# A change to a kernel

A Trainium2 kernel in raw Bass. Each change is traced through the code before it is run; then its result is given, and at the end why.

## The inputs

From the reference program:

~~~python
D_MODEL = 1024
BATCH = 1
SEQ = 256
DEPTH = 1
GRID_W = 64
CTX_LEN = 256
N_MIXERS = 4
N_MOD = 6
EPS = 1e-6
FFN_HIDDEN = -(-8 * D_MODEL // (3 * 256)) * 256
GLA_HEADS = 4
GLA_QK = D_MODEL // 2
GLA_VD = D_MODEL
GLA_DK = GLA_QK // GLA_HEADS
GLA_DV = GLA_VD // GLA_HEADS
GLA_RANK = 16
GLA_GATE_NORM = 16.0
GLA_CHUNK = 64
GLA_IN = 2 * GLA_QK + GLA_VD + D_MODEL + 2 * GLA_RANK
HY_SHORT = 3
HY_BANDS = 16
HY_EMB = 1 + 2 * HY_BANDS
HY_FILTER_DIM = 64
HY_DECAY_TARGET = 1e-2
HY_FAST_DECAY = 0.3
HY_SLOW_DECAY = 1.5
ML_HEADS = 4
ML_INNER = 2 * D_MODEL
ML_DH = ML_INNER // ML_HEADS
ML_BLOCK = 4
ML_NBLOCKS = ML_INNER // ML_BLOCK
ML_CONV = 3
ML_CHUNK = 64
S5_GROUP = 16
S5_GROUPS = D_MODEL // S5_GROUP
S5_STATE = 64
S5_DT_MIN = 1e-3
S5_DT_MAX = 1e-1
N_GLA = (DEPTH + 3) // N_MIXERS
N_HY = (DEPTH + 2) // N_MIXERS
N_ML = (DEPTH + 1) // N_MIXERS
N_S5 = DEPTH // N_MIXERS
CHUNK = 64
A_HEADS = 8
A_DK = 128
A_DV = 128
A_CONV = 4
A_W = A_HEADS * A_DV
B_HEADS = 16
def setup_inputs(seed=0):
    out = dict(first_inputs(seed))
    for name, value in second_inputs(seed + 1).items():
        if name != "x":
            out[name + "_2"] = value
    return out
def setup_inputs(seed=0):
    import zlib
    import numpy as np
    out = dict(_drawn_inputs(seed))
    spreads = {}
    factors = {'gla_norm_g': 5.529,
     'b_ada_2': 3.086,
     'b_gate_2': 8.0,
     'a_log_2': 5.908,
     'norm_a_2': 8.0,
     'rel_bias_2': 5.005,
     'ln1_b_2': 2.781,
     'b_conv_ffn_2': 7.932,
     'ln2_b_2': 2.849}
    for name, (base, spread) in spreads.items():
        noise = np.random.default_rng([zlib.crc32(name.encode()), seed]).standard_normal(out[name].shape)
        drawn = base * np.exp(spread * noise) if base else spread * noise
        out[name] = jnp.asarray(drawn.astype(out[name].dtype))
    for name, factor in factors.items():
        out[name] = (out[name] * factor).astype(out[name].dtype)
    return out
~~~

## The kernel

This version passes the check below. Parts that the changes do not touch are left out, as marked.

~~~python
from contextlib import ExitStack
import concourse.bass as bass
from concourse import mybir
import numpy as np
F32 = mybir.dt.float32
F32R = mybir.dt.float32r
I32 = mybir.dt.int32
ALU = mybir.AluOpType
ACT = mybir.ActivationFunctionType
AX_X = mybir.AxisListType.X
P = 128
D = 1024
KT = D // P
T = 256
# ... lines 15 to 19 left out
GH, GDK, GDV = 4, 128, 256
DH, DDK = 8, 128
BH, BDH = 16, 64
REL = 320
# ... lines 24 to 26 left out
RAW, PARTS, TURNS = 6, 4, 4
LAYERS = [("mod_first", "R", 8), ("gla_k", "S", 2), ("gla_q", "S", 2), ("gla_r", "S", 4),
# ... lines 29 to 35 left out
def plan_stream():
    laid, first, stream, count_of = [], {}, [], {"S": 0, "R": 0, "A": 0}
    turn = 0
    for layer, pattern, count in LAYERS:
        first[layer] = (count_of["S"], turn)
        for n in range(count):
            for kind in pattern:
                if kind == "R":
                    laid.append((kind, n // 2 + 4 * (n % 2)))
                else:
                    laid.append((kind, LAID[layer] + n if kind == "S" and layer in LAID else count_of[kind]))
                stream.append((kind, count_of[kind]))
                count_of[kind] += 1
# ... lines 49 to 56 stand in the diff
           ("ln2_g_2", 8), ("ln2_b_2", 8), ("conv_ffn_2", 132), ("b_conv_ffn_2", 44)]
COL, NCOL = {}, 0
for _name, _n in COLUMNS:
    COL[_name] = NCOL
    NCOL += _n
CONSTANTS, GLA_CONSTANTS, ALL_CONSTANTS = 10, 16, 56
# ... lines 63 to 66 left out
ADDED = [p for p, name in enumerate(SOLVE) if name in ("T2", "T4", "T8", "W")]
# ... lines 68 to 74 left out
for _i in range(8):
    FILL.update({("pair", _i): 70 + 4 * _i, ("rest", _i): 72 + 4 * _i})
FILL.update({("a", 1): 104, ("a", 2): 108, ("a", 3): 112, "ended": 112})
def tended(step):
# ... lines 79 to 87 left out
    return FILL[order[order.index(step) - 1]]
def two_blocks(nc, panels, x, ctx_x, columns, c_rows, w_glr, w_gate, w_beta_a, head_rows, rel_bias, out):
    _, first, stream, halves = plan_stream()
    row_of = {entry: n for n, entry in enumerate(stream)}
    place = {entry: u for u, entry in enumerate(halves)}
    with ExitStack() as ctx:
        def sb(name, shape, dt=F32, scope=ctx):
            return scope.enter_context(nc.sbuf_tensor(name, shape, dt))
        signals = {}
        def S(name):
            if name not in signals:
                signals[name] = ctx.enter_context(nc.semaphore(name))
            return signals[name]
        PB = ctx.enter_context(nc.psum_tensor("panel_banks", [P, TURNS, 512], F32))
        MB = ctx.enter_context(nc.psum_tensor("work_banks", [P, 4, 512], F32))
# ... lines 103 to 105 left out
        xt = sb("x_t", [P, KT, T])
# ... lines 107 to 111 left out
        modc = sb("mod_cols", [P, 48, 2])
        mod2 = sb("mod2_cols", [P, 48])
        sc_a = sb("scale_a", [P, 2, 8])
        gcol = sb("gate_cols", [P, 8])
        rs = sb("rs", [P, 512])
        eps = sb("eps", [P, 4])
        m16t, m16, d32, d64, ident64 = (rs[:, n * 64:n * 64 + 64] for n in range(5))
        dec = sb("g_decay", [P, 8, 4])
        ends = sb("g_ends", [P, 8])
        above = rs[:, T:T + P]
        below = rs[:, T + P:T + 2 * P]
        mod_flat = modc[:].rearrange("p a b -> p (a b)")
# ... lines 124 to 129 left out
        with ExitStack() as scope:
            hhi = sb("act_hi", [P, 16, T], F32R, scope)
            hlo = sb("act_lo", [P, 16, T], F32R, scope)
# ... lines 133 to 136 left out
        def arena(name, size, scope):
            tensor, at = sb(name, [P, size], F32, scope), [0]
            def take(*shape, at_=None):
                n = int(np.prod(shape))
                start = at[0] if at_ is None else at_
                if at_ is None:
                    at[0] += n
# ... lines 144 to 150 left out
            take.at = at
            return take
        WORK = 25600
        with ExitStack() as scope:
# ... lines 155 to 160 left out
            g_a = take(GH, 4, T, at_=take.at[0] - 4096)
            e_at = take.at[0]
# ... lines 163 to 168 left out
            s_at = take.at[0]
# ... lines 170 to 175 left out
            xc = take(KT, T, at_=e_at + 2048)
            sq1 = take(KT, 2 * T, at_=e_at + 4096)
            mod_rows = take(8, 256, at_=GH * T)
            cpad = take(KT, 32, at_=0)
            group_sum = ends[:, 0:2]
            h1 = take(KT, 2 * T, at_=s_at)
# ... lines 182 to 197 left out
        with ExitStack() as scope:
            take = arena("mix_work", WORK, scope)
            m_at = take.at[0]
# ... lines 201 to 210 left out
            t_at = take.at[0]
# ... lines 212 to 225 left out
            bv = take(2, D, at_=m_at + 2048)
            bx = take(BH, T, at_=m_at + 8192)
            bp = take(4, 384, at_=m_at + 12288)
            bpt = take(4, 384, at_=m_at)
            bst = take(4, 8, at_=m_at + 13824)
            ga = take(16, T, at_=m_at + 14336)
# ... lines 232 to 237 stand in the diff
        def _(sp):
            for u, (loaded, n, part) in enumerate(halves):
                if u >= RAW:
                    kind, i, h = halves[u - RAW]
                    if kind != "R":
                        sp.wait_ge(S(RELEASE[kind]), 2 * i + h + 1)
# ... lines 244 to 246 left out
                sp.dma_start(raw[:, u % RAW], panels[row_of[loaded, n]][:, part * HALF:part * HALF + HALF])\
# ... lines 248 to 253 left out
        def _(pool):
# ... lines 255 to 267 left out
            step(pool.memset(cpad, 0.0))
# ... lines 269 to 280 left out
                            keep(v, ALU.is_ge, -(size // 2), [[-size, 64 // size], [0, size]], 1)
                            keep(v, ALU.is_ge, size // 2 - 1, [[0, 64 // size], [-1, size]], 0)
            step(pool.memset(twice_diag[:], 1.0))
            keep(twice_diag[:], ALU.not_equal, 0, [[-1, P]], 1, 2.0)
            step(pool.memset(eps[:, 0:1], EPS_RMS))
            step(pool.memset(eps[:, 1:2], EPS_LN))
# ... lines 287 to 301 stand in the diff
            step(pool.memset(above, 1.0))
            keep(above, ALU.is_ge, -1, [[-1, P]], 1)
            step(pool.memset(below, 1.0))
            keep(below, ALU.is_ge, -1, [[1, P]], -1)
            assert made[0] == GLA_CONSTANTS, made[0]
# ... lines 307 to 313 left out
            for n, b in enumerate((0, 2)):
# ... lines 315 to 321 left out
        def _(pe):
            split = [0]
            turn = [0]
            def parts_of(j, k):
                s = (2 * j + k // 4) % PARTS
                return whi[:, s], wlo[:, s]
            def open_half(j, h):
                pe.wait_ge(S("parts_ready"), 2 * j + h + 1)
            def take_turn():
                t = turn[0]
                turn[0] += 1
                if t >= TURNS:
                    pe.wait_ge(S("panel_evacuated"), t - TURNS + 1)
                return t % TURNS
            def three_pass(out_, weights, moving, start, stop):
                (a_hi, a_lo), (b_hi, b_lo) = weights, moving
                for p, (a, b) in enumerate(((a_hi, b_hi), (a_hi, b_lo), (a_lo, b_hi))):
                    ins = pe.matmul(out_, a, b, start=start and p == 0, stop=stop and p == 2,
                                    skip_group_check=True)
                return ins
            def quarter(j, h, m, b, x_unit, nf=1, ready=None):
                o = PB[:, b[m], :] if nf == 2 else PB[:, b[0], m * T:m * T + T]
                for k in range(4 * h, 4 * h + 4):
                    w0 = k % 4 * 256 + m * P
                    if ready and m == 0:
                        pe.wait_ge(S(ready), k + 1)
                    ins = three_pass(o, tuple(w[:, w0:w0 + P] for w in parts_of(j, k)),
                                     tuple(v[:, x_unit(k):x_unit(k) + nf, :] for v in (hhi, hlo)),
                                     start=(k == 0 and (nf == 2 or m == 0)), stop=(k == KT - 1))
                if m:
                    ins.then_inc(S("multiplied"), 1)
            def panel(j, x_unit, nf=1, ready=None):
                b = [take_turn() for _ in range(nf)]
                for h in range(2):
                    open_half(j, h)
                    for m in range(2):
                        quarter(j, h, m, b, x_unit, nf, ready)
            def token_quarter(j, h, n, b, x_unit, tile):
                unit, t0 = tile
                for k in range(4 * h, 4 * h + 4):
                    ins = three_pass(PB[:, b, (n % 2) * 256:(n % 2) * 256 + 256],
                                     tuple(v[:, x_unit(k) + unit, t0:t0 + P] for v in (hhi, hlo)),
                                     tuple(w[:, k % 4 * 256:k % 4 * 256 + 256] for w in parts_of(j, k)),
                                     start=(k == 0 and n % 2 == 0), stop=(k == KT - 1))
                return ins
            def token_panel(j, x_unit, tiles):
                b = [take_turn() for _ in range(len(tiles) // 2)]
                for h in range(2):
                    open_half(j, h)
                    for n, tile in enumerate(tiles):
# ... lines 372 to 391 stand in the diff
            pe.wait_ge(S("c_ready"), 1)
            row_product(0)
            def input_sum(n, signal):
                pe.wait_ge(S("squares_folded"), n + 1)
                pe.matmul(MB[:, 0, n * T:n * T + T], ones[:, 0:P], sq1[:, 0, n * T:n * T + T], start=True, stop=True)\
                    .then_inc(S(signal), 1)
            input_sum(0, "x_sum")
            row_product(1)
            turn_rows(0)
            input_sum(1, "norm_sum")
            row_product(2)
            row_product(3)
# ... lines 404 to 423 stand in the diff
            for k in range(KT):
                for g in range(4):
                    ins = pe.matmul(MB[32 * g:32 * g + 32, 0, 0:P], wgl[:, k, :], h1[:, k, g * P:g * P + P],
                                    start=(k == 0), stop=(k == KT - 1))
                    if k == KT - 1:
# ... lines 429 to 441 left out
            for h in range(2):
                open_half(j, h)
                for m in range(2):
                    quarter(j, h, m, b, pair, 2)
# ... lines 446 to 449 left out
            for _ in range(6):
                panel(j, pair)
# ... lines 452 to 461 left out
            def lat_scores():
                pe.wait_ge(S("lat_keys"), 1)
                for h in range(GH):
                    pe.wait_ge(S("ctx_weights"), h + 1)
                    for n, (key, query) in enumerate(((g_k1[:, h, 0:P], g_q1[:, h, 0:P]), (g_k2[:, 0, h, :], g_q2[:, 0, h, :]),
# ... lines 467 to 486 left out
            def gla_norm(h):
                pe.wait_ge(S("gla_squares"), h + 1)
                for v in range(2):
                    ins = pe.matmul(PB[:, h // 2, (h % 2) * T:(h % 2) * T + T], ones[:, 0:P], g_sq[:, h, v, :],
# ... lines 491 to 493 left out
            for i in range(4):
                token_panel(j, pair, [(0, 0), (0, P), (1, 0), (1, P)])
# ... lines 496 to 513 left out
            def idle_products(n):
                for _ in range(n):
                    pe.matmul(MB[:, 3, 0:T], hhi[:, 8, 0:P], hhi[:, 9, :], start=True, stop=True)
            def norm_part(name, count, r, src, bank=0, signal="norm_sum", tiles=1):
                pe.wait_ge(S(name), count + r + 1)
                for k in range(2 * r, 2 * r + tiles):
                    ins = pe.matmul(MB[:, bank, 0:T], ones[:, 0:P], src[:, k, :], start=(k == 0),
# ... lines 521 to 535 left out
            for r in range(4):
                if r == 0:
                    pe.wait_ge(S("norm_factor"), 2)
# ... lines 539 to 543 left out
            def project_hidden(j, first_turn, name):
                turn[0] = first_turn
                banks = {}
                def part(f, m):
# ... lines 548 to 559 left out
                for i in range(11):
                    f = 2 * i
                    if i == 0:
                        tile(0, range(6))
                        tile(1, range(6))
                        for n in range(2):
                            tile(n, (6, 7)).then_inc(S("multiplied"), 1)
                    elif i < 10:
                        for n in range(2):
                            tile(f + n, range(KT)).then_inc(S("multiplied"), 1)
                    else:
# ... lines 571 to 573 left out
                        for m in range(KT):
                            for n in range(2):
                                ins = part(f + n, m)
                                if m == KT - 1:
                                    ins.then_inc(S("multiplied"), 1)
# ... lines 579 to 583 left out
            pe.wait_ge(S("norm_factor"), 3)
# ... lines 585 to 587 left out
            for i in range(12):
# ... lines 589 to 600 left out
                pe.wait_ge(S("norm_factor"), 4)
# ... lines 602 to 614 left out
            def fill(step):
                while filled[0] < FILL.get(step, 0):
# ... lines 617 to 625 left out
                    else:
                        ins = token_quarter(j + q // 4, q // 2 % 2, q % 2, held[0], single, (0, q % 2 * P))
                        if q % 2:
                            ins.then_inc(S("multiplied"), 1)
# ... lines 630 to 650 left out
            def solve_step(t, p):
# ... lines 652 to 658 left out
                elif p - 1 in ADDED:
                    pe.wait_ge(S(f"added{t}"), ADDED.index(p - 1) + 1)
# ... lines 661 to 757 left out
            def band_out(i):
# ... lines 759 to 763 left out
                for n in range(2):
                    for m, r in enumerate(HALVES):
                        o = PB[r, out_bank[0], i % 2 * T:i % 2 * T + T]
# ... lines 767 to 775 left out
            for i in range(8):
# ... lines 777 to 779 left out
                fill(("pair", i))
# ... lines 781 to 810 left out
        def _(act):
# ... lines 812 to 814 left out
            act.dma_start(xt[:], x).then_inc(S("x_landed"), 16)
            act.dma_start(xc, ctx_x).then_inc(S("ctx_landed"), 16)
# ... lines 817 to 823 left out
            def upper_half(v):
                while done[0] <= min(v, 2 * N_SPLIT - 1):
                    v_, (j, h) = done[0], divmod(done[0], 2)
                    u = place["S", j, h]
                    act.wait_ge(S(f"landed{u % RAW}"), 16 * (u // RAW + 1))
                    if v_ >= PARTS:
                        act.wait_ge(S("multiplied"), v_ - PARTS + 1)
                    act.activation(whi[:, v_ % PARTS, :], raw[:, u % RAW, :], ACT.Copy)\
                        .then_inc(S("upper_ready"), 1)
                    done[0] += 1
            def upper_parts(j):
                upper_half(2 * j + 1)
            def product(j):
                upper_half(2 * j + 4)
                act.wait_ge(S("multiplied"), 2 * j + 2)
            def factor(out_, sums, n, which, name):
                then(act.activation(out_, sums, ACT.Ln, scale=1.0 / n, bias=eps[:, which:which + 1]))
                act.activation(out_, out_, ACT.Exp, scale=-0.5).then_inc(S(name), 1)
# ... lines 842 to 844 left out
            act.wait_ge(S("columns_landed"), 16)
            act.wait_ge(S("constants"), 1)
            act.activation(cpad.rearrange("p k c -> p c k")[:, 0:2, :], cols[:, 0:16].rearrange("p (a b) -> p a b", a=2), ACT.Silu)\
                .then_inc(S("c_ready"), 1)
            exp_table()
# ... lines 850 to 866 stand in the diff
            act.wait_ge(S("x_landed"), 16)
            act.activation(sq1[:, 4:8, 0:T], xt[:, 4:8], ACT.Square).then_inc(S("input_squares"), 1)
            act.wait_ge(S("constants"), CONSTANTS)
            act.wait_ge(S("x_sum"), 1)
            factor(rs[:, 0:T], MB[:, 0, 0:T], D, 0, "x_factor")
            act.wait_ge(S("ctx_landed"), 16)
            act.activation(sq1[:, 0:4, T:2 * T], xc[:, 0:4], ACT.Square).then_inc(S("input_squares"), 1)
            read_rows(1)
# ... lines 875 to 890 stand in the diff
            act.dma_start(w_ba[:], w_beta_a).then_inc(S("small_landed"), 16)
            act.dma_start(hrow, head_rows).then_inc(S("small_landed"), 16)
            upper_parts(1)
            turn = 0
            def bank():
                nonlocal turn
                turn += 1
                return PB[:, (turn - 1) % TURNS, :]
            def pair(b):
                return b.rearrange("p (a b) -> p a b", a=2)
            def evacuate_keys(i):
                for m in range(2):
                    act.activation(g_k[:, 2 * i + m, :], bank(), ACT.Copy).then_inc(S("panel_evacuated"), 1)
# ... lines 904 to 906 left out
            def soft(d):
# ... lines 908 to 910 left out
                then(act.activation(e4, e4, ACT.Exp, scale=-1.0))
                upper_half(6 + d)
                act.activation(e4, e4, ACT.Ln, bias=eps[:, 2:3]).then_inc(S("gate_soft"), 1)
            def decays(d):
                act.wait_ge(S("cumulated"), d + 1)
                q4, k4, dec4 = g_q1[:, 4 * d:4 * d + 4, :], g_k1[:, 4 * d:4 * d + 4, :], dec[:, 4 * d:4 * d + 4, :]
                act.activation(k4, q4, ACT.Exp, scale=-1 / 16).then_inc(S("gate_exp"), 1)
                act.activation(dec4, dec4, ACT.Exp, scale=1 / 16)
                act.activation(q4, q4, ACT.Exp, scale=1 / 16)
                for i in range(4 * d, 4 * d + 4):
                    ins = act.activation(g_k3[:, i, :], g_x[:, i, T:2 * T], ACT.Exp, scale=-1 / 16, bias=ends[:, i:i + 1])
                ins.then_inc(S("gate_exp"), 1)
            def evacuate_queries(i):
                act.wait_ge(S("multiplied"), 2 * j + 2)
                act.activation(g_q[:, 2 * i:2 * i + 2, :], pair(bank()), ACT.Copy).then_inc(S("panel_evacuated"), 1)
            soft(0)
            soft(1)
            upper_half(8)
            product(1)
            evacuate_keys(1)
            upper_half(9)
            j = 2
            evacuate_queries(0)
            upper_half(10)
            decays(0)
            upper_half(11)
            j = 3
            evacuate_queries(1)
            upper_half(14)
            decays(1)
            upper_half(15)
            j = 4
            for i in range(4):
                product(j)
                act.activation(g_r[:, 2 * i:2 * i + 2, :], pair(bank()), ACT.Silu).then_inc(S("panel_evacuated"), 1)
# ... lines 946 to 953 left out
            def gla_factor(n):
                act.wait_ge(S("gla_norm_sum"), n + 1)
                factor(g_rs[:, 2 * n:2 * n + 2, :].rearrange("p a b -> p (a b)"), PB[:, n, :], GDV, 0, "gla_factor")
            for i in range(4):
                if i < 2:
                    product(j)
                act.wait_ge(S("multiplied"), 2 * j + 2)
                for m in range(2):
                    act.activation(g_v[:, 2 * m:2 * m + 2, i * GDV:i * GDV + GDV], pair(bank()), ACT.Copy)\
# ... lines 963 to 966 left out
                for h in range(GH):
                    if i == 0:
                        act.wait_ge(S("ctx_scores"), h + 1)
                        act.activation(g_a[:, h, 2:4, :], pair(MB[:, h, :]), ACT.Copy).then_inc(S("ctx_weights"), 1)
                    elif i == 1:
                        act.wait_ge(S("lat_scores"), h + 1)
                        act.activation(g_a[:, h, 0:2, :], pair(MB[:, h, :]), ACT.Copy).then_inc(S("lat_weights"), 1)
# ... lines 974 to 979 left out
            def upper_tiles(name, src, done_name, base=0, ready=0, bias=None):
                for k in range(KT):
                    act.wait_ge(S(name), ready + k + 1)
                    if bias is None:
                        ins = act.activation(hhi[:, base + k, :], src(k), ACT.Copy)
                    else:
                        ins = act.activation(hhi[:, base + k, :], src(k), ACT.Identity, bias=bias(k))
                    ins.then_inc(S(done_name), 1)
            for k in range(KT):
# ... lines 989 to 992 left out
                act.activation(hhi[:, k, :], g_o[:, k // 2, k % 2, :], ACT.Copy).then_inc(S("gla_hi"), 1)
            upper_parts(13)
            def evacuate_scaled(b, r, scale):
                act.activation(sq2[:, 2 * r:2 * r + 2, :], pair(b), ACT.Square).then_inc(S("squares"), 1)
# ... lines 997 to 1001 left out
            for i in range(4):
                if i < 2:
                    product(j)
                act.wait_ge(S("multiplied"), 2 * j + 2)
# ... lines 1006 to 1022 left out
            def hidden_upper(i, name):
                act.wait_ge(S(name), i + 1)
                act.activation(fhi[:, i, :], f_g[:, i % 2, :], ACT.Copy).then_inc(S("panel_evacuated"), 1)
# ... lines 1026 to 1041 left out
            def hidden_out(count, r):
                if r < 3:
                    act.wait_ge(S("hidden_out"), 3 * count + r + 1)
                else:
                    act.wait_ge(S("multiplied"), 2 * j)
            act.wait_ge(S("gains_ready"), 2)
            for r in range(4):
                hidden_out(0, r)
                b = bank()
                act.activation(sq2[:, 2 * r:2 * r + 2, :], pair(b), ACT.Square).then_inc(S("squares"), 1)
# ... lines 1052 to 1058 left out
            for r in range(4):
# ... lines 1060 to 1063 left out
                for k in (2 * r, 2 * r + 1):
                    act.wait_ge(S("h3_ready"), k + 1)
                    act.activation(hhi[:, k, :], h3[:, k, :], ACT.Copy).then_inc(S("h3_hi"), 1)
            upper_parts(j + 1)
            def delta_rows():
                act.wait_ge(S("beta_a_sum"), 2)
                act.activation(hb[:, 1, :], MB[0:DH, 0, 0:T], ACT.Exp, scale=-1.0)
                act.activation(hm[:, 4, :], MB[32:40, 0, 0:T], ACT.Abs, bias=hrow[:, 1:2]).then_inc(S("rows_act"), 1)
# ... lines 1072 to 1075 left out
            for i in range(12):
                product(j)
                b = bank()
                for m in range(2):
                    ins = act.activation(cy[:, i % 2, m, :], b[:, m * T:m * T + T], ACT.Identity,
                                         scale=col("conv_a_2", 72 + 2 * i + m))
# ... lines 1082 to 1104 left out
            def tend(step):
                while 2 * taken[0] + 2 <= tended(step):
# ... lines 1107 to 1109 left out
                    if g % 2:
                        act.wait_ge(S("multiplied"), 2 * j + g + 1)
# ... lines 1112 to 1126 left out
            act.activation(rs2, all_banks, ACT.Ln, bias=eps[:, 0:1]).then_inc(S("sums_read"), 1)
            act.wait_ge(S("sums_read"), 1)
            act.activation(rs2, rs2, ACT.Exp, scale=-0.5).then_inc(S("qk_factor"), 1)
            tend("k_sums")
            act.wait_ge(S("qk_sums"), 2)
            act.activation(rsq, all_banks, ACT.Ln, bias=eps[:, 0:1]).then_inc(S("sums_read"), 1)
# ... lines 1133 to 1136 left out
            act.activation(rsq, rsq, ACT.Exp, scale=-0.5).then_inc(S("qk_factor"), 1)
# ... lines 1138 to 1140 left out
            for p in range(len(SOLVE)):
                for t in range(2):
                    dst = {"A": s_a, "N2": s_w, "N2T": s_n, "N4": s_nt, "N4T": s_w, "N8": s_n, "T": s_nt, "U": s_w}\
                        .get(SOLVE[p])
                    if dst:
                        act.wait_ge(S(f"solve_product{t}"), 2 * p + 2 if p < 15 else p + 16)
                        r = slice(0, P) if p < 15 else slice(64 * (p - 15), 64 * (p - 15) + 64)
                        act.activation(flat(dst[t][r]), MB[r, 2 * t + p % 2, :], ACT.Copy).then_inc(S(f"copied{t}"), 1)
# ... lines 1149 to 1158 left out
            for c, name in enumerate(("begun", "corrected")):
                act.wait_ge(S("corrected"), c + 1)
                act.activation(vn[c], flat(MB[:, 0:2, :]), ACT.Copy).then_inc(S("v_new"), 1)
                if c:
                    act.wait_ge(S("band_masked"), 1)
                    src = bass.AP(rel_bias.tensor, 0, [[1, 64], [REL, BH], [1, T]])
                    act.dma_start(bx[64:128, :, :], src).then_inc(S("bias_landed"), 16)
                    src = bass.AP(rel_bias.tensor, 0, [[1, 64], [REL, BH], [1, T - 64]])
                    act.dma_start(bx[0:64, :, 64:T], src).then_inc(S("bias_landed"), 16)
# ... lines 1168 to 1170 left out
            for b in range(4):
                act.wait_ge(S("delta_out"), b + 1)
                act.activation(odq[:, 2 * b:2 * b + 2, :], pair(MB[:, b, :]), ACT.Square).then_inc(S("delta_squares"), 1)
# ... lines 1174 to 1188 left out
            for i in range(8):
# ... lines 1190 to 1192 left out
                act.activation(bpt[:, 2 * (i % 2):2 * (i % 2) + 2, :], MB[:, 2:4, 0:384], ACT.Copy).then_inc(S("probs_turned"), 1)
# ... lines 1194 to 1196 left out
                if i == 6:
                    act.wait_ge(S("band_scores"), BH)
                    act.wait_ge(S("delta_gated"), 2)
                    act.activation(flat(hhi[:, 8:16, :]), flat(od), ACT.Copy).then_inc(S("oa_hi"), 1)
                if i % 2:
                    act.wait_ge(S("band_out"), 2 * i + 2)
                    act.activation(ob[:, i - 1:i + 1, :], pair(bank()), ACT.Copy).then_inc(S("panel_evacuated"), 1)
                if i == 7:
                    act.wait_ge(S("multiplied"), 2 * j + 48)
                    act.wait_ge(S("panel_evacuated"), first["branch_a"][1])
                    act.activation(flat(hhi[:, 0:8, :]), flat(ob), ACT.Copy).then_inc(S("ob_hi"), 1)
# ... lines 1208 to 1219 left out
            for i in range(4):
                product(j)
                act.activation(yb[:, 2 * i:2 * i + 2, :], pair(bank()), ACT.Copy).then_inc(S("panel_evacuated"), 1)
# ... lines 1223 to 1230 left out
            for i in range(4):
                product(j)
                b = bank()
                for m in range(2):
                    f = 2 * i + m
                    ins = act.activation(y3[:, f, :], b[:, m * T:m * T + T], ACT.Identity,
                                         scale=mod2[:, 16 + f:17 + f])
# ... lines 1238 to 1240 left out
            def layer_norm(count):
                act.wait_ge(S("ln_sum"), count)
                act.activation(rs[:, 0:T], MB[:, 0, 0:T], ACT.Copy, scale=1.0 / D).then_inc(S("ln_mean"), 1)
# ... lines 1244 to 1250 left out
            upper_tiles("ln_scaled", lambda k: h2[:, k, :], "h4_hi", bias=lambda k: sc_a[:, 0, k:k + 1])
            for i in range(22):
                product(j)
                b = bank()
                for m in range(2):
                    ins = act.activation(f_u[:, i % 2, m, :], b[:, m * T:m * T + T], ACT.Identity,
                                         scale=col("conv_ffn_2", 88 + 22 * m + i),
                                         bias=col("b_conv_ffn_2", 22 * m + i))
# ... lines 1259 to 1262 left out
                if 6 <= i < 6 + KT:
                    act.wait_ge(S("ln_scaled"), KT + i - 5)
                    act.activation(xt[:, i - 6, :], y3[:, i - 6, :], ACT.Identity, bias=col("ln1_b_2", i - 6))\
# ... lines 1266 to 1275 left out
            for r in range(4):
                hidden_out(1, r)
                b = bank()
                for m in range(2):
                    f = 2 * r + m
                    ins = act.activation(y3[:, f, :], b[:, m * T:m * T + T], ACT.Identity,
                                         scale=mod2[:, 40 + f:41 + f])
                ins.then_inc(S("panel_evacuated"), 1)
            layer_norm(2)
            for k in range(KT):
                act.wait_ge(S("ln_scaled"), 2 * KT + k + 1)
                act.activation(f_out[:, k, :], y3[:, k, :], ACT.Identity, bias=col("ln2_b_2", k)).then_inc(S("out_ready"), 1)
        @block.vector
        def _(dve):
# ... lines 1290 to 1295 left out
            def lower_half(v):
                while done[0] <= min(v, 2 * N_SPLIT - 1):
                    v_, (j, h) = done[0], divmod(done[0], 2)
                    u = place["S", j, h]
                    dve.wait_ge(S("upper_ready"), v_ + 1)
                    dve.tensor_tensor(wlo[:, v_ % PARTS, :], raw[:, u % RAW, :],
                                      whi[:, v_ % PARTS, :].bitcast(F32), ALU.subtract)\
                        .then_inc(S("parts_ready"), 1)
                    done[0] += 1
            def lower_parts(j):
                lower_half(2 * j + 1)
# ... lines 1307 to 1315 left out
            def accumulate_half():
# ... lines 1317 to 1321 left out
                dst = modc[:, 16 + f, 0:1] if f < 32 else mod2[:, f - 32:f - 31]
                dve.wait_ge(S(f"landed{u % RAW}"), 16 * (u // RAW + 1))
                dve.tensor_tensor_reduce(raw[:, u % RAW, :], raw[:, u % RAW, :], cwide[:], 1.0, 0.0,
                                         ALU.mult, ALU.add, dst).then_inc(S("accumulated"), 1)
# ... lines 1326 to 1329 left out
            then(dve.tensor_tensor(group_sum, ident[:, 0:2], ident[:, 32:34], ALU.add))
            then(dve.tensor_tensor(group_sum, group_sum, ident[:, 64:66], ALU.add))
            then(dve.tensor_tensor(group_sum, group_sum, ident[:, 96:98], ALU.add))
            dve.wait_ge(S("columns_landed"), 16)
            dve.wait_ge(S("x_landed"), 16)
            def fold_input(n, src, mine):
                part = slice(n * T, n * T + T)
                then(dve.tensor_tensor(sq1[:, mine, part], src[:, mine], src[:, mine], ALU.mult))
                dve.wait_ge(S("input_squares"), n + 1)
                then(dve.tensor_tensor(sq1[:, 0:4, part], sq1[:, 0:4, part], sq1[:, 4:8, part], ALU.add))
                then(dve.tensor_tensor(sq1[:, 0:2, part], sq1[:, 0:2, part], sq1[:, 2:4, part], ALU.add))
                dve.tensor_tensor(sq1[:, 0, part], sq1[:, 0, part], sq1[:, 1, part], ALU.add).then_inc(S("squares_folded"), 1)
            fold_input(0, xt[:], slice(0, 4))
            dve.wait_ge(S("ctx_landed"), 16)
            fold_input(1, xc, slice(4, 8))
            def h1_scale(q):
                f = 2 * q
# ... lines 1347 to 1375 stand in the diff
            dve.tensor_copy(glr, MB[:, 0, 0:P]).then_inc(S("glr_ready"), 1)
            lower_half(4)
            def gate_bias(d):
                dve.wait_ge(S("gate_sum"), 4 * d + 4)
                for i in range(4):
                    dve.tensor_scalar(g_x[:, 4 * d + i, :].rearrange("p (a b) -> p a b", a=4), MB[:, :, i * P:i * P + P],
                                      col("gla_b_gate", 4 * d + i), None, ALU.add).then_inc(S("gate_biased"), 1)
            gate_bias(0)
            lower_half(5)
            gate_bias(1)
            lower_half(6)
            dve.wait_ge(S("constants"), GLA_CONSTANTS)
            def cumulate(d):
# ... lines 1389 to 1391 left out
                if d:
                    lower_half(9)
                x4 = x4 if d == 0 else x4[:, ::-1]
                for n in range(2):
                    v = slice(n * D, n * D + D)
                    ins = dve.tensor_tensor_scan(x4[:, v], resets[:, v], x4[:, v], 0.0, ALU.mult, ALU.add)
                    if n == 0:
                        lower_half(7 + 3 * d)
                then(ins)
                lower_half(8 + 3 * d)
# ... lines 1402 to 1419 left out
            lower_half(12)
            dve.wait_ge(S("panel_evacuated"), 4)
            decay_keys(0)
            lower_half(14)
            then(decay_keys(1))
            lower_half(15)
# ... lines 1426 to 1430 left out
            lower_half(16)
# ... lines 1432 to 1465 left out
            then(dve.tensor_tensor(modc[:, 16:40, 0], modc[:, 16:40, 0], col("mod_b", 16, 24), ALU.add))
            dve.tensor_tensor(gcol[:], modc[:, 16:24, 0], col("norm_g", 8, 8), ALU.mult)\
                .then_inc(S("gains_ready"), 1)
            def lower_tile(k, src, name, base=0, bias=None):
                dve.wait_ge(S(name + "_hi"), k + 1)
                hi, lo = hhi[:, base + k, :].bitcast(F32), hlo[:, base + k, :]
                if bias is None:
# ... lines 1473 to 1495 left out
            def fold(wait_for, count, name):
                dve.wait_ge(S(wait_for), count)
                r = (count - 1) % 4
                dve.tensor_tensor(sq2[:, 2 * r, :], sq2[:, 2 * r, :], sq2[:, 2 * r + 1, :], ALU.add).then_inc(S(name), 1)
# ... lines 1500 to 1506 left out
            def add_normed(r):
                dve.wait_ge(S("dve_step"), steps[0])
                dve.tensor_tensor(group(xt, r), group(xt, r), group(y1, r), ALU.add).then_inc(S("x_new"), 1)
            def normed(count, r):
                if r == 0:
                    dve.wait_ge(S("norm_factor"), count)
# ... lines 1513 to 1523 left out
            dve.wait_ge(S("norm_factor"), 3)
# ... lines 1525 to 1625 left out
            for b, ti, tj, row, op in ((0, 0, 0, 0, ALU.subtract), (2, 1, 1, 0, ALU.subtract), (1, 1, 0, 2, ALU.add)):
                dve.tensor_tensor(dm[:, :, b * P:b * P + P], eg[:, :, ti * P:ti * P + P],
                                  over_tokens(gl_tok[:, row, tj, :], P), op).then_inc(S("decay_diff"), 1)
# ... lines 1629 to 1752 left out
            def merge(i):
                dve.wait_ge(S("panel_evacuated"), first["branch_b"][1] + i + 1)
                then(dve.tensor_tensor(group(yb, i), group(yb, i), ga[:, 8 + 2 * i:10 + 2 * i, :], ALU.mult))
                dve.tensor_tensor(group(ya, i), group(ya, i), group(yb, i), ALU.add).then_inc(S("merged"), 1)
            def residual(turn, r):
                dve.wait_ge(S("panel_evacuated"), turn + r + 1)
                then(dve.scalar_tensor_tensor(group(y3, r), group(xt, r), ALPHA, group(y3, r), ALU.mult, ALU.add))
                dve.tensor_tensor(sq2[:, 2 * r, :], y3[:, 2 * r, :], y3[:, 2 * r + 1, :], ALU.add).then_inc(S("ln_in"), 1)
# ... lines 1761 to 1901 left out
~~~

## The check

Each version is built for the chip and then run in the instruction-level simulator with its race detector on. The run must end, and the outputs must be finite and agree with the reference within bounds. A version can fail by a data race, a semaphore race, a deadlock, NaN or inf, wrong values, a read of memory that it has not written, or a refusal by the build. The simulator fills memory that was never written with NaN and refuses most reads of bytes that still belong to an earlier tile.

## Change 1, to the kernel above

~~~diff
--- before.py
+++ after.py
@@ -49,8 +49,9 @@
         turn += {"gla_k": 2 * count, "gla_v": 2 * count, "mod_first": 0, "mods": 0, "ffn_in": 22, "ffn_out": 4, "ffn_out_rest": 0, "down_rest": 0, "band_q": 2 * count,
                  "down": 4, "gates": count + BH // 4}.get(layer, count)
     halves = [(kind, i, h) for kind, i in stream for h in range(2)]
-    halves.remove(("S", 0, 0))
-    halves.insert(halves.index(("R", 6, 0)), ("S", 0, 0))
+    for part, row in ((0, 4), (1, 7)):
+        halves.remove(("S", 0, part))
+        halves.insert(halves.index(("R", row, 0)), ("S", 0, part))
     return laid, first, stream, halves
 COLUMNS = [("c", 8), ("c_ctx", 8), ("mod_b", 48), ("norm_g", 32), ("gla_b_gate", 8), ("gla_norm_g", 2),
            ("b_ada_2", 48), ("b_gate_2", 16), ("conv_a_2", 96), ("norm_a_2", 1), ("ln1_g_2", 8), ("ln1_b_2", 8),
@@ -232,6 +233,8 @@
             ya = take(KT, T, at_=m_at + 18432)
             yb = take(KT, T, at_=m_at + 20480)
             ob = take(KT, T, at_=m_at + 22528)
+        def row_bank(a):
+            return PB[:, a % TURNS] if a not in (4, 5) else MB[:, a - 2]
         rows_dram = nc.dram_tensor("delta_rows", (DH, 2 * T), F32)
         block = ctx.enter_context(nc.Block())
         @block.sync
@@ -287,15 +290,11 @@
             step(pool.memset(eps[:, 2:3], 1.0))
             step(pool.memset(wgp, 0.0))
             assert made[0] == CONSTANTS, made[0]
+            pool.wait_ge(S("mods_read"), 3)
             for g in range(4):
                 for d in range(2):
                     pool.dma_start(wgp[32 * g + 16 * d:32 * g + 16 * d + 16, 512 * d:512 * d + 512], w_gate[d])\
                         .then_inc(S("gate_w_landed"), 16)
-            for n, (name, src) in enumerate((("x_factor", xt[:]), ("norm_factor", xc))):
-                pool.wait_ge(S(name), 1)
-                for k in range(KT):
-                    pool.tensor_tensor(h1[:, k, n * T:n * T + T], src[:, k, :], rs[:, n * T:n * T + T], ALU.mult)\
-                        .then_inc(S("h1_scaled"), 1)
             pool.wait_ge(S("h1_lo"), KT)
             step(pool.memset(resets, 1.0))
             step(pool.memset(resets.rearrange("p (a b) -> p a b", b=T)[:, :, 0], 0.0))
@@ -372,20 +371,21 @@
                         ins = token_quarter(j, h, n, b[n // 2], x_unit, tile)
                     ins.then_inc(S("multiplied"), 1)
             def row_product(a):
-                if a >= TURNS:
+                if a > 5:
                     pe.wait_ge(S("rows_read"), a - TURNS + 1)
                 for h in range(2):
                     u = place["R", a, h]
                     pe.wait_ge(S(f"landed{u % RAW}"), 16 * (u // RAW + 1))
                     for g in range(4):
-                        pe.matmul(PB[32 * g:32 * g + 32, a % TURNS, 0:256], cpad[:, 4 * h + g, :],
+                        pe.matmul(row_bank(a)[32 * g:32 * g + 32, 0:256], cpad[:, 4 * h + g, :],
                                   raw[:, u % RAW, g * 256:g * 256 + 256], start=(h == 0), stop=(h == 1))\
                             .then_inc(S(f"rows{g}"), 1)
             def turn_rows(q):
                 for a in (2 * q, 2 * q + 1):
                     pe.wait_ge(S("rows_read"), a + 1)
                     for m in range(2):
-                        o = MB[:, (q + 1) % 4, 4 * (a % 2) + 2 * m:4 * (a % 2) + 2 * m + 2]
+                        at = 8 * q + 4 * (a % 2) + 2 * m
+                        o = MB[:, 1, at:at + 2]
                         rows = slice(m * P, m * P + P)
                         ins = pe.matmul(o, mod_rows[:, a, rows], group_sum, start=True, stop=True)
                 ins.then_inc(S("rows_turned"), 1)
@@ -404,20 +404,29 @@
             turn_rows(1)
             row_product(4)
             row_product(5)
-            turn_rows(2)
-            row_product(6)
-            row_product(7)
             pair = lambda k: 2 * k
             j = 0
             b = [take_turn() for _ in range(2)]
-            open_half(j, 0)
-            quarter(j, 0, 0, b, pair, 2, "h1_lo")
-            pe.wait_ge(S("norm_factor"), 1)
+            def key_tile(k):
+                if k % 4 == 0:
+                    open_half(0, k // 4)
+                pe.wait_ge(S("h1_lo"), k + 1)
+                for m in range(2):
+                    w0 = k % 4 * 256 + m * P
+                    ins = three_pass(PB[:, b[m], :], tuple(w[:, w0:w0 + P] for w in parts_of(0, k)),
+                                     tuple(v[:, 2 * k:2 * k + 2, :] for v in (hhi, hlo)),
+                                     start=(k == 0), stop=(k == KT - 1))
+                if k % 4 == 3:
+                    ins.then_inc(S("multiplied"), 1)
+            key_tile(0)
+            row_product(6)
+            turn_rows(2)
+            key_tile(1)
+            row_product(7)
+            key_tile(2)
             turn_rows(3)
-            quarter(j, 0, 1, b, pair, 2)
-            open_half(j, 1)
-            for m in range(2):
-                quarter(j, 1, m, b, pair, 2, "h1_lo")
+            for k in range(3, KT):
+                key_tile(k)
             j += 1
             pe.wait_ge(S("small_landed"), 16)
             pe.wait_ge(S("mods_read"), 4)
@@ -850,17 +859,15 @@
             def read_rows(a):
                 for g in range(4):
                     act.wait_ge(S(f"rows{g}"), 2 * a + 2)
-                act.activation(mod_rows[:, a, :], PB[:, a % TURNS, 0:256], ACT.Copy).then_inc(S("rows_read"), 1)
+                act.activation(mod_rows[:, a, :], row_bank(a)[:, 0:256], ACT.Copy).then_inc(S("rows_read"), 1)
+            def h1_shift(q, s):
+                for k in (2 * q, 2 * q + 1):
+                    act.wait_ge(S("h1_scaled"), 2 * q + 2 * s + k + 1)
+                    o = h1[:, k, s * T:s * T + T]
+                    act.activation(o, o, ACT.Identity, bias=modc[:, k, s:s + 1]).then_inc(S("h1_ready"), 1)
             def h1_upper(q):
-                act.wait_ge(S("mods_read"), q + 1)
                 for k in (2 * q, 2 * q + 1):
-                    act.wait_ge(S("h1_scaled"), KT + k + 1)
-                    o = h1[:, k, T:2 * T]
-                    act.activation(o, o, ACT.Identity, scale=sc_a[:, 1, k:k + 1], bias=modc[:, k, 1:2])\
-                        .then_inc(S("h1_ready"), 1)
-                for k in (2 * q, 2 * q + 1):
-                    act.wait_ge(S("h1_ready"), k + 1)
-                    act.wait_ge(S("h1_x"), k + 1)
+                    act.wait_ge(S("h1_ready"), 2 * q + 3 + k)
                     act.activation(hhi[:, 2 * k:2 * k + 2, :].rearrange("p a b -> p (a b)"), h1[:, k, :], ACT.Copy)\
                         .then_inc(S("h1_hi"), 1)
             read_rows(0)
@@ -875,16 +882,24 @@
             act.wait_ge(S("norm_sum"), 1)
             factor(rs[:, T:2 * T], MB[:, 0, T:2 * T], D, 0, "norm_factor")
             read_rows(2)
+            h1_shift(0, 0)
             read_rows(3)
+            h1_shift(0, 1)
+            upper_half(0)
             h1_upper(0)
             read_rows(4)
+            h1_shift(1, 0)
+            h1_shift(1, 1)
             read_rows(5)
             h1_upper(1)
-            upper_half(0)
+            read_rows(6)
+            upper_half(1)
+            h1_shift(2, 0)
+            h1_shift(2, 1)
             h1_upper(2)
-            read_rows(6)
             read_rows(7)
-            upper_half(1)
+            h1_shift(3, 0)
+            h1_shift(3, 1)
             h1_upper(3)
             act.dma_start(cwide[:], bass.AP(c_rows.tensor, 0, [[0, P], [1, D]])).then_inc(S("c_landed"), 16)
             act.wait_ge(S("small_landed"), 16)
@@ -1347,29 +1362,30 @@
                 dve.wait_ge(S("rows_turned"), q + 1)
                 for n in range(2):
                     ins = dve.tensor_tensor(modc[:, 8 * n + f:8 * n + f + 2, :],
-                                            MB[:, (q + 1) % 4, 4 * n:4 * n + 4].rearrange("p (a b) -> p a b", b=2),
+                                            MB[:, 1, 8 * q + 4 * n:8 * q + 4 * n + 4].rearrange("p (a b) -> p a b", b=2),
                                             over_tokens(col("mod_b", 8 * n + f, 2), 2), ALU.add)
                 then(ins)
                 dve.scalar_tensor_tensor(sc_a[:, :, f:f + 2], modc[:, 8 + f:10 + f, :].rearrange("p k s -> p s k"), 1.0,
                                          over_tiles(col("norm_g", f, 2), 2), ALU.add, ALU.mult).then_inc(S("mods_read"), 1)
                 dve.wait_ge(S("mods_read"), q + 1)
-                for k in (f, f + 1):
-                    dve.wait_ge(S("h1_scaled"), k + 1)
-                    o = h1[:, k, 0:T]
-                    dve.tensor_scalar(o, o, sc_a[:, 0, k:k + 1], modc[:, k, 0:1], ALU.mult, ALU.add).then_inc(S("h1_x"), 1)
+                for n, (name, src) in enumerate((("x_factor", xt[:]), ("norm_factor", xc))):
+                    dve.wait_ge(S(name), 1)
+                    for k in (f, f + 1):
+                        dve.scalar_tensor_tensor(h1[:, k, n * T:n * T + T], src[:, k, :], sc_a[:, n, k:k + 1],
+                                                 rs[:, n * T:n * T + T], ALU.mult, ALU.mult).then_inc(S("h1_scaled"), 1)
             def h1_lower(q):
                 for k in (2 * q, 2 * q + 1):
                     dve.wait_ge(S("h1_hi"), k + 1)
                     lower(flat(hlo[:, 2 * k:2 * k + 2, :]), h1[:, k, :], flat(hhi[:, 2 * k:2 * k + 2, :]), "h1_lo")
             h1_scale(0)
+            lower_half(0)
             h1_lower(0)
             h1_scale(1)
             h1_lower(1)
-            lower_half(0)
             h1_scale(2)
+            lower_half(1)
             h1_lower(2)
             h1_scale(3)
-            lower_half(1)
             h1_lower(3)
             lower_parts(1)
             dve.wait_ge(S("glr_sum"), 4)
~~~

### Trace

1. The hunks in order.
- `plan_stream`: S(0,0) moves before R(4,0), S(0,1) before R(7,0); this alters `place`, slots `u % RAW` and the SP release waits.
- `row_bank(a)`: rows 4 and 5 go to MB banks 2 and 3, the others to PB `a % 4`.
- Pool: adds a wait `mods_read >= 3` before the `wgp` DMAs and drops the `h1` scaling loop.
- `row_product`, `turn_rows`: the wait is only for `a > 5`; turned rows go to MB bank 1, columns `8q..8q+7`.
- PE: `key_tile(k)` interleaved with rows 6, 7 and turns 2, 3; the `norm_factor` wait is dropped.
- ACT: `h1_shift` is new, `h1_upper` has new counts, the order is new.
- DVE: `h1_scale` reads MB bank 1 and does the scaling; `lower_half(0/1)` move earlier.

2. Stream order. Now R0..R3 are u 0-7, S00 is u 8, R4 9-10, R5 11-12, R6 13-14, S01 15, R7 16-17, S10 18. The load of u waits for the release of u-6.
- u 14 (R6,1) needs S00 released. DVE `lower_half(0)` follows `h1_scale(0)` and `upper_half(0)`, and neither needs R6.
- u 15 needs R(4,0) consumed; u 16 and 17 need R(4,1) and R(5,0). All are consumed before `key_tile(0)`.
- u 19, 20 and 21 need R6 and S01 released; `lower_half(1)` needs only u 15.
The release wait for kind R is left out and is not traced. No cycle appears in the printed lines.

3. Counts of `h1_scaled`. DVE increments in the order (q, n, k), so the value is `4q + 2n + (k-2q) + 1 = 2q + 2n + k + 1`. `h1_shift` waits for `2q + 2s + k + 1`: (0,0) gives 1, 2; (0,1) gives 3, 4; (3,1) gives 15, 16. These match.
`h1_ready` follows the same order. `h1_upper` waits for `2q + 3 + k`: 3, 4 for q=0, and 15, 16 for q=3. Each value is the s=1 increment for that k and includes the s=0 one. One engine increments each semaphore.
The bias `modc[:, k, s]` is written before `then(ins)` on DVE, ahead of `h1_scaled`. The value `src * sc_a * rs + modc` is as before. `sc_a` is fenced by `dve.wait_ge(S("mods_read"), q + 1)`.

4. Could the engines wait in a cycle?
- ACT `h1_shift(0,0)` needs `h1_scale(0)`, which needs `turn_rows(0)` and both factors; all are issued earlier.
- `h1_shift(1,·)` needs `turn_rows(1)`, which needs `rows_read` 4, and DVE past `h1_lower(0)`, which needs `h1_upper(0)`; both are earlier on ACT.
- `read_rows(6)` needs `row_product(6)`, after `key_tile(0)`, which needs `parts_ready` 1 and `h1_lo` 1; both come early.
- `h1_shift(2,·)` needs `turn_rows(2)`, which needs `rows_read` 6, given by `read_rows(5)`.
- DVE `lower_half(1)` needs `upper_half(1)`, issued before `h1_shift(2,0)`.
- `read_rows(7)` needs `key_tile(1)` (`h1_lo` 2). `key_tile(2)` needs `h1_lo` 3. `turn_rows(3)` needs `read_rows(7)`, whose producer precedes it.
The chain is acyclic.

5. PB banks 0 and 1. `key_tile` writes `b = [0, 1]`, last read by `read_rows(0)` and `read_rows(1)`; `turn_rows(0)` waited for `rows_read` 2. Rows 6 and 7 write PB 2 and 3 after `rows_read` 3 and 4. Each accumulation has its own bank, so `start=True` of a row product clears no key bits. `multiplied` rises at k=3 and k=7, twice as before.

6. MB banks 2 and 3. Rows 4 and 5 are their first writers here. ACT reads them, and `turn_rows(2)` waits for `rows_read` 6 before any later PE use. That is ordered.

7. MB bank 1: does the next turn collide with the read of the previous one? Before the change each q had its own bank, `(q + 1) % 4`. Now all four turns write bank 1 on all 128 partitions, and DVE `h1_scale(q)` reads columns `8q..8q+7` after `rows_turned >= q + 1`.
- `turn_rows(1)` waits only for `rows_read` 3 and 4, and the row products before it wait only on `landed`.
- `rows_read` 3 comes from `read_rows(2)`. On ACT its predecessors wait on `rows`, `x_sum`, `norm_sum`, `constants`, ACT's own `act_step` and the landings. `norm_sum` rests on `squares_folded` 2, which DVE raises before `h1_scale(0)` begins.
- So the first matmuls of `turn_rows(1)`, for a=2 into columns 8 to 11, have no edge from the DVE read of columns 0 to 7. `h1_shift(0, 0)`, which waits on `h1_scaled`, stands after `read_rows(2)`, so only a=3 (`rows_read` 4) is ordered behind that read.
- Later trips: `turn_rows(2)` follows `rows_read` 5, from `read_rows(4)`, which precedes `h1_shift(1, 0)`. `key_tile(0)` and `row_product(6)` wait for `h1_lo` 1 and `rows_read` 3 only. The a=4 writes to columns 16 to 19 are unordered against the read in `h1_scale(1)`.
- `turn_rows(3)`: `rows_read` 7 precedes `h1_shift(2, 0)`, and `h1_lo` 3 precedes `h1_scale(2)` on DVE. The gap is the same.
The Trainium skill, "PSUM — Partial Sum Buffer", states that a TensorE write and a VectorE read in one bank and quadrant collide even on disjoint columns, and that guards go by bank. This is a bank conflict with no ordering wait, three times over. The data itself survives, since `start=True` clears bits only.

8. The dropped `pe.wait_ge(S("norm_factor"), 1)`. It guarded `turn_rows(3)` writing MB bank 0, which no longer happens. The gate product into MB bank 0 waits for `mods_read` 4. That follows DVE's wait on `norm_factor` in `h1_scale(0)`, so the ACT read of bank 0 is covered. `input_sum(1)` against the `x_factor` read is unchanged code.

9. Pool. The removed loop carried waits on both factors; the later writes of `resets`, `above` and `below` sit behind `h1_lo >= 8`, which follows every DVE read of `rs`. The `wgp` DMAs now wait for `mods_read` 3, which is later than both factors, and the memset was already counted in `constants`. The placement of `wgp` is left out.
DVE writes `h1` at `s_at` after the factors, as Pool did. Its SBUF operands all start at partition 0, which is legal. No space grows.

10. Weighing. Counts, values and deadlock checks close. The one fault on the printed lines is step 7: the TensorE write to MB bank 1 for a=2 is unordered with the VectorE read of the same bank in `h1_scale(0)`, and the missing edge holds on every schedule. The bytes are disjoint, so a pass remains possible if the detector compares addresses only. The forecast is a data race by PSUM bank conflict, first at `turn_rows(1)`.

Verdict before the run: it fails with a data race (chance of passing: 22 in 100).

### Result

The version failed with a data race.

~~~text
PsumBankConflict: PSUM bank conflict (core 0): PE WRITE(work_banks) and the earlier DVE READ(work_banks) both use PSUM bank 5, partitions 0-31, and nothing orders them: the earlier instruction is DVE instruction #13 and engine PE is only synchronized with DVE instructions through #11.
Prior Instruction I-11049 : DVE TensorTensor out=[dt.float32@mod_cols_set+16:[[96, 128], [1, 4]]] in=[dt.float32@work_banks_set+516:[[2048, 128], [1, 4]], dt.float32@columns_set+24:[[475, 128], [1, 2], [0, 2]]] op=AluOpType.add  update:S[dve_step]++1
Current Instruction I-1012 :  PE Matmult wait:S[rows_read]>=3 out=[dt.float32@work_banks_set+520:[[2048, 128], [1, 2]]] in=[dt.float32@g_ends_set:[[8, 128], [1, 2]], dt.float32@gla_work_set+1536:[[25600, 128], [1, 128]]] start_tensor_calc=True stop_tensor_calc=True tile_size=(128, 128) tile_position=(0, 0) 
~~~

## Trying a fix

Step 7 found it: `work_banks_set+520` is `MB` bank 1, column 8, the a=2 write behind `rows_read` 3; `+516` is the n=1 read in `h1_scale(0)`, DVE #13. A repair that keeps all turns in one bank needs PE ordered after that read, for every q above 0; `mods_read` q supplies it.

~~~diff
--- before.py
+++ after.py
@@ -382,4 +382,6 @@
                             .then_inc(S(f"rows{g}"), 1)
             def turn_rows(q):
+                if q:
+                    pe.wait_ge(S("mods_read"), q)
                 for a in (2 * q, 2 * q + 1):
                     pe.wait_ge(S("rows_read"), a + 1)
~~~

Increment q of `mods_read` follows both bank reads of `h1_scale(q - 1)`, so all three reuses are ordered. It needs only `rows_turned` q and, for q above 1, `h1_lower(q - 2)`, whose inputs precede `turn_rows(q)`; no cycle appears. Increment q+1 needs `rows_turned` q+1, after this wait, so no semaphore race arises. Banks 2 and 3 stay covered by `rows_read` 6. The first fault may hide another in left-out placements or slot releases, so some doubt remains. Chance of passing: 80 in 100.

The patched version passed the check.

The run confirms that `mods_read` q orders the bank against DVE's reads; the patched version was not run on a chip, and the waits at turns 2 and 3 were not tested alone. The patch cures the fault. It also orders each later turn behind the previous `sc_a` product, which the bank itself does not require. Standing `read_rows(2)`, `read_rows(4)` and `read_rows(6)` behind `h1_shift(0, 0)`, `h1_shift(1, 0)` and `h1_shift(2, 0)` would also order it (not run).

"It needs only" is false: increment 2 also needs `lower_half(0)` and both factors. `key_tile(0)` already waits for `h1_lo` 1, which follows them, before `turn_rows(2)`, so no cycle results.

## Why change 1 failed

The deciding rule comes from the message and the Trainium skill, "PSUM — Partial Sum Buffer", which agree: two engines in one bank and quadrant need ordering even on disjoint columns. Before the change each turn had its own bank, `(q + 1) % 4`, and the `norm_factor` wait covered bank 0.

By that page a chip is harmed whenever the accesses overlap: `PSUM_COLLISION`, status 1004, and mostly wrong data for the reader (not run).

The trace in hindsight. The forecast was right. Step 7 decided it and named the reported pair. Its gaps at turns 2 and 3 hold on recount (not run alone); the patched version closes both.

Step 7, "The data itself survives", is false for an overlap on a chip: the PSUM page it cites says colliding readers mostly get wrong data.

Step 2, "`lower_half(1)` needs only u 15", is false: `upper_half(1)` stands after `read_rows(6)`, so u 13 and 14 are needed too. No cycle results.

Step 4 asks too much of `h1_shift(0, 0)`: it waits for `h1_scaled` 1 and 2, which `h1_scale(0)` raises before its wait on `norm_factor`, so of the two factor waits there only the one on `x_factor` stands before it. The conclusion does not change.

Step 7's "only" at `key_tile(0)` and `row_product(6)` is false as worded: it omits `parts_ready` 1, which `lower_half(0)` raises before `h1_scale(1)`, and the `landed` waits of row 6. Its conclusion does not change.

The result settles step 10's doubt: for this PSUM pair of two engines the detector compares banks, not addresses only. Step 2 rested on left-out release waits, step 9 on the left-out placement of `wgp`.

To carry over. When a change packs successive matmul outputs into different columns of one PSUM bank, in the same quadrants, check for each trip that a wait of TensorE leads back to the other engine's read of the previous trip, starting with the first matmul of the trip. Disjoint columns do not replace that wait.
